# A change to a kernel

A Trainium2 kernel in raw Bass. Each change is traced through the code before it is run; then its result is given, and at the end why.

## The inputs

From the reference program:

~~~python
D_MODEL = 1024
BATCH = 1
SEQ = 256
DEPTH = 1
PLE_DIM = 256
EPS = 1e-6
RET_HEADS = 4
RET_DK = 128
RET_DV = 128
RET_CHUNK = 128
SWA_HEADS = 8
SWA_KV_HEADS = 2
SWA_GROUP = SWA_HEADS // SWA_KV_HEADS
SWA_HD = 64
WINDOW = 128
N_GROUPS = 4
EXPERTS_PER_GROUP = 8
N_EXPERTS = N_GROUPS * EXPERTS_PER_GROUP
EXPERT_FF = 256
TOP_K = 2
RET_QK = RET_HEADS * RET_DK
RET_V = RET_HEADS * RET_DV
SWA_Q = SWA_HEADS * SWA_HD
SWA_KV = SWA_KV_HEADS * SWA_HD
IN_SPLITS = (RET_QK, RET_QK, RET_V, RET_V, SWA_Q, SWA_KV, SWA_KV, D_MODEL, D_MODEL)
IN_WIDTH = sum(IN_SPLITS)
DEPTH_2 = 2
CTX_LEN = 256
GRID_W = 64
N_BRANCHES = 3
NA_HEADS = 8
NA_HEAD_DIM = 64
NA_WIDTH = NA_HEADS * NA_HEAD_DIM
NA_WIN_H = 8
NA_WIN_W = 16
GM_GROUPS = 4
GM_CHUNK = 128
GM_GROUP_DIM = 128
GM_WIDTH = GM_GROUPS * GM_GROUP_DIM
MLA_HEADS = 8
MLA_Q_RANK = 256
MLA_KV_RANK = 128
MLA_NOPE = 64
MLA_ROPE = 32
MLA_V = 64
MLA_QK = MLA_NOPE + MLA_ROPE
ROPE_AXIS_PAIRS = MLA_ROPE // 4
ROPE_THETA = 10000.0
def setup_inputs(seed=0):
    out = dict(first_inputs(seed))
    for name, value in second_inputs(seed + 1).items():
        if name != "x":
            out[name + "_2"] = value
    return out
def setup_inputs(seed=0):
    import zlib
    import numpy as np
    out = dict(_drawn_inputs(seed))
    spreads = {}
    factors = {'ret_gn_g': 3.67,
     'q_norm_g': 4.237,
     'k_norm_g': 4.325,
     'b_router_group': 3.081,
     'b_router_expert': 2.678,
     'ple_gate_norm_g': 8.0,
     'ple_norm_g': 6.32,
     'ctx_2': 3.168,
     'g_norm1_2': 8.0,
     'g_norm2_2': 5.313,
     'na_q_gain_2': 8.0,
     'na_k_gain_2': 8.0,
     'na_rpb_2': 43.308,
     'gm_ln_g_2': 8.0,
     'gm_ln_b_2': 8.0,
     'gm_b_s_2': 8.0,
     'mla_cq_gain_2': 8.0,
     'mla_ckv_gain_2': 8.0,
     'mla_w_uq_2': 2.936,
     'mla_q_gain_2': 8.0,
     'mla_k_gain_2': 8.0,
     'attn_sinks': 8.0}
    for name, (base, spread) in spreads.items():
        noise = np.random.default_rng([zlib.crc32(name.encode()), seed]).standard_normal(out[name].shape)
        drawn = base * np.exp(spread * noise) if base else spread * noise
        out[name] = jnp.asarray(drawn.astype(out[name].dtype))
    for name, factor in factors.items():
        out[name] = (out[name] * factor).astype(out[name].dtype)
    return out
~~~

## The kernel

This version passes the check below. Parts that the changes do not touch are left out, as marked.

~~~python
from contextlib import ExitStack
import numpy as np
import concourse.bass as bass
from concourse import mybir
F32 = mybir.dt.float32
F32R = mybir.dt.float32r
ALU = mybir.AluOpType
ACT = mybir.ActivationFunctionType
AX = mybir.AxisListType
P = 128
D = 1024
KD = D // P
S = 256
# ... lines 14 to 24 left out
MLA_H, MLA_QK, MLA_NOPE, MLA_ROPE, MLA_V = 8, 96, 64, 32, 64
FFN = 4 * D
HEADS = [h + kind * MLA_H for h in range(MLA_H) for kind in range(2)]
C1 = dict(rq=0, rk=512, rv=1024, rg=1536, sq=2048, sk=2560, sv=2688, gates=2816)
C2 = dict(k=0, v=512, ckv=1024, kr=1152, q=1184, u=1696, gv=2208, cq=2720, gates=2976)
# ... lines 30 to 43 left out
SLOT = 2048
CHUNK = 1024
BUFS = 3
FIRST = 2
# ... lines 48 to 55 left out
LANE = 32
LANES = P // LANE
# ... lines 58 to 64 left out
def experts_of(r):
    if r == 0:
        return list(range(LANES))
    first = LANES + 3 * (r - 1) - sum(x < r for x in TWO)
# ... lines 69 to 73 left out
class Plan:
    def __init__(self):
# ... lines 76 to 78 left out
        self.tiles = []
        self.tile_at = {}
        self.freed = {}
        self.read = {"act": 0, "dve": 0, "root": 0}
# ... lines 83 to 91 left out
        self.before = []
        self.last_on = {}
        self.held = {}
    def rotate(self, banks):
        self.banks = banks
        self.turn = len(self.tiles)
    def block(self, name, source, kt, cols):
        self.block_at[name] = len(self.blocks)
        self.blocks.append((name, source, kt, cols))
    def tile(self, name, reader, block=None, bank=None):
        at = len(self.tiles)
        if bank is None:
            bank = self.banks[(at - self.turn) % len(self.banks)]
        else:
            self.turn += 1
        self.bank_at[name] = bank
        self.before.append(self.last_on.get(bank))
        self.last_on[bank] = at
        self.tile_at[name] = at
        self.tiles.append((name, reader))
        self.read[reader] += 1
        self.freed[name] = (reader, self.read[reader])
        if block is not None:
            self.block_end[block] = ("tile", len(self.tiles))
    def chunk(self, block, k0, kn, c0, cn, end, tile):
        self.chunks.append((self.block_at[block], k0, kn, c0, cn))
        self.chunk_end.append(end)
        self.chunk_tile.append(tile)
        self.floors.append(self.floor)
        self.block_end[block] = ("chunk", len(self.chunks))
    def fm(self, names, source, reader, behind=None):
        for i in range(0, len(names), 2):
            n = min(2, len(names) - i)
            name = "w_" + names[i]
            self.block(name, source[:, i * P:(i + n) * P], KD, n * P)
            for j in range(n):
                self.tile(names[i + j], reader)
# ... lines 129 to 134 stand in the diff
        for c in range(2):
            for j in range(2):
                self.tile(names[2 * c + j], reader)
            self.chunk(name, 0, KD // 2, c * 2 * P, 2 * P, ("tile", len(self.tiles)), len(self.tiles))
    def fm_halves(self, names, source, reader, norm):
        a, b = names
        self.block("w_" + a, source, KD, 2 * P)
        self.tile(a + "_0", reader)
        self.tile(b + "_0", reader)
        self.tile(a + "_1", reader)
        self.chunk("w_" + a, 0, KD, 0, P, ("tile", len(self.tiles)), len(self.tiles))
        self.tile(norm + "_0", "act")
        self.tile(b + "_1", reader)
        self.chunk("w_" + a, 0, KD, P, P, ("tile", len(self.tiles)), len(self.tiles))
        self.tile(norm + "_1", "act")
    def tm(self, name, source, n_tiles, cols, reader):
        t0 = len(self.tiles)
        if cols < 512:
            self.block("w_" + name, source, KD, cols)
            for j in range(n_tiles):
                self.tile(f"{name}{j}", reader)
            self.chunk("w_" + name, 0, KD, 0, cols, ("tile", len(self.tiles)), len(self.tiles))
            return
        for hf in range(2):
            self.block(f"w_{name}{hf}", source[hf * 512:hf * 512 + 512, :], 4, cols)
        for j in range(n_tiles):
            self.tile(f"{name}{j}", reader)
        for q in range(4):
            if q < 3:
                self.parts += 1
            end = ("part", self.parts) if q < 3 else ("tile", len(self.tiles))
            self.chunk(f"w_{name}{q // 2}", 2 * (q % 2), 2, 0, cols, end, t0 if q < 3 else len(self.tiles))
    def fence(self):
        self.floor = len(self.tiles)
    def finish(self):
        need, last, land = [], 0, []
        for b, (name, *_) in enumerate(self.blocks):
# ... lines 172 to 177 left out
        for i, (b, *_) in enumerate(self.chunks):
# ... lines 179 to 182 left out
        self.split_by = [sum(n <= t for n in need) for t in range(len(self.tiles))]
def four(name, j0=0):
    return [f"{name}{j0 + j}" for j in range(4)]
def merge_blocks(plan, L, w_in, gates, w_o, T, behind=None):
    for b, w in enumerate(w_o):
        for hf in range(2):
# ... lines 189 to 193 left out
            plan.fm(four(f"{L}gate{b}{hf}"), w_in[:, c:c + 512], "act", behind if b == hf == 0 else None)
# ... lines 195 to 199 left out
def out_blocks(plan, L, w):
    if L == "A":
        plan.rotate((1, 2, 3))
    if L != "B0":
        plan.fm([f"{L}out{j}" for j in range(KD)], w, "dve")
        return
    plan.fm([f"{L}out{j}" for j in range(KD - 2)], w[:, 0:D - 2 * P], "dve")
    plan.fm_halves([f"{L}out{j}" for j in (KD - 2, KD - 1)], w[:, D - 2 * P:D], "dve", "B0n2")
NORM_SLOTS = (dict(q=(0, 1), cq=(2, 3), kr=(4, 5), gv=(6, 7), v=(8, 9)),
              dict(q=(0, 1), kr=(2, 3), gv=(4, 5), v=(6, 7)))
def norms_after(l, slot):
    return NORM_SLOTS[l].get(slot, ())
def make_plan(t):
    plan = Plan()
    plan.tile("n_mix", "act")
    w = t["w_in"]
    at = lambda name, n=512: w[:, C1[name]:C1[name] + n]
    plan.fm(four("sq"), t["w_sq"], "act")
    plan.fm(["sk", "svf"], at("sk", 2 * P), "act")
    plan.fm(four("rq"), at("rq"), "act", {j: [(f"hn1_{j}", "act")] + [("sv", "act")] * (j == 0) for j in range(3)})
    plan.rotate(tuple(range(ACC)))
    plan.fm(four("rk")[0:2], at("rk")[:, 0:2 * P], "act")
    plan.rotate((0, 1))
    plan.fm(four("rk")[2:4], at("rk")[:, 2 * P:4 * P], "act")
    plan.tm("rv", at("rv"), ST, 512, "act")
    plan.fm(four("rg"), at("rg"), "act", {j: [(f"ret_s{j}", "dve"), (f"ret_y{j}", "act")] for j in range(RET_H)})
    plan.rotate(tuple(range(2 * ACC)))
    merge_blocks(plan, "A", w, C1["gates"], [t["w_ret_o"], t["w_swa_o"]], S,
                 {0: [("ret_mean0", "dve"), ("ret_mean1", "dve")], 1: [("ret_var0", "root"), ("ret_var1", "root")]})
    out_blocks(plan, "A", t["w_out"])
# ... lines 230 to 232 left out
    plan.n_before_moe = len(plan.blocks)
# ... lines 234 to 236 left out
    plan.fm([f"pleg{j}" for j in range(8)], t["w_ple_gate"], "act")
    for l in range(2):
        L = f"B{l}"
        tok = 2 * S if l == 0 else S
        w = t["w_in_2"][l]
        at = lambda name, n=512: w[:, C2[name]:C2[name] + n]
        if l == 0:
            plan.tile(f"{L}n1", "act")
        def norm_tiles(slot):
            for i in norms_after(l, slot):
                plan.tile(f"{L}norm{i}", "act", None, 4 + i % 4)
        plan.fm(four(L + "k"), at("k"), "act")
        plan.fm(four(L + "q"), at("q"), "act")
# ... lines 250 to 256 stand in the diff
        plan.tm(L + "v", at("v"), 4, 512, "act")
        norm_tiles("v")
        plan.rotate((0, 1, 2, 3))
        plan.fm(four(L + "u"), at("u"), "act", {2: [(f"{L}mix{j}", "dve", None, 4 + j) for j in range(tok // P)]})
        plan.held[l] = dict(plan.last_on)
        plan.fence()
        plan.block(L + "uq", t["w_uq"][l], 2, MLA_H * P)
        plan.block(L + "ukv", t["w_ukv"][l], 1, MLA_H * (P + MLA_V))
        n = 2 * MLA_H
        def raw(i):
            plan.tile(f"{L}raw{i}", "dve", L + ("uq" if i < MLA_H else "ukv"))
        plan.rotate((4, 5, 6, 7))
        raw(HEADS[0])
        for at_head, i in enumerate(HEADS):
# ... lines 271 to 281 left out
        def up(g):
            plan.fm([f"{L}up{g * GT + j}" for j in range(GT)], t["ffn_w1"][l][:, g * D:g * D + D], "act")
        def down(g):
            w, names = t["ffn_w2"][l][g * D:g * D + D, :], [f"{L}down{g}_{j}" for j in range(KD)]
            if l or g < GROUPS_F - 1:
                plan.fm(names, w, "dve")
            else:
                plan.fm(names[0:KD - 2], w[:, 0:D - 2 * P], "dve")
# ... lines 290 to 297 left out
def program(nc, t, out):
    plan = make_plan(t)
    ctx = ExitStack()
    with ctx:
        def sb(name, shape, dtype=F32):
            return ctx.enter_context(nc.sbuf_tensor(name, shape, dtype))
        def views(name, shape, name_r, shape_r):
            place = ExitStack()
            whole = place.enter_context(nc.sbuf_tensor(name, shape, F32))
            place.close()
            return whole, sb(name_r, shape_r, F32R)
        def sem(name):
            return ctx.enter_context(nc.semaphore(name))
        X = sb("X", [P, KD, 2 * S])
        HXW, HX = views("HXW", [P, 4 * SLOT], "HX", [P, 2, KD, 2 * S])
        HHF, HLF, HH, HL = HXW[:, 0:2 * SLOT], HXW[:, 2 * SLOT:4 * SLOT], HX[:, 0, :, :], HX[:, 1, :, :]
        ring = sb("ring", [P, RING, SLOT])
        A, AR = views("A", [P, 16384], "AR", [P, 16384])
# ... lines 316 to 320 left out
        CST = sb("CST", [P, 3, P])
        VEC = sb("VEC", [P, N_VEC])
        LC = sb("LC", [P, N_LC])
        ROPE = sb("ROPE", [P, 2 * S + 2 * P])
        MOD = sb("MOD", [P, 2, 48, 2])
        MA = sb("MA", [P, 2, 2, KD])
        SM = sb("SM", [P, 320])
        JUNK = sb("JUNK", [P, D])
# ... lines 329 to 335 stand in the diff
            at = VEC_AT[name][0] + k
            return VEC[:, at:at + 1]
        def cut(at, n, w):
            return A[:, at:at + n * w].rearrange("p (n w) -> p n w", n=n)
        SG = cut(10240, 4, 512)
        NS = cut(4096, KD, 512)
        NS2 = cut(0, KD, 512)
        RQ, RK, RV, RG = cut(0, 4, S), cut(1024, 4, S), cut(2048, ST, 512), cut(3072, 4, S)
        QK, SV, YR, YS = cut(4096, 5, S), cut(5632, ST, P), cut(5888, 4, S), cut(6912, 4, S)
        SVF = TMP[:, 0, 0:S]
        RSM = cut(7936, 2, 384)
        BRET = BR[:, 0:1536].rearrange("p (h n) -> p h n", h=RET_H)
        BSWA = BR[:, 1536:3584].rearrange("p (h n) -> p h n", h=SWA_H)
        XN = cut(0, KD, S)
# ... lines 350 to 355 left out
        XS = cut(0, 2, KD * P).rearrange("p g (d n) -> p g d n", d=KD)
        YHI, YLO = AR[:, 2048:3072], AR[:, 3072:4096]
        HT = cut(4096, ST, D)
        GAT = cut(6144, 2 * ST, P).rearrange("p (g t) n -> p g t n", g=2)
        SCA = AR[:, 6656:7168].rearrange("p (b n) -> p b n", b=2)
        TW = cut(7168, 2, S)
        HID, HIDT = cut(7680, 2, S), cut(8192, 2, S)
        TG = A[:, 8704:8704 + P]
        LT = A[0:36, 8960:8960 + S]
        SC = cut(14336, 2, D)
# ... lines 366 to 380 left out
        RX, at = {}, 0
        for name, n in (("logits", 36 * ST), ("equal", 8 * ST), ("best", ST), ("gmax", ST), ("m1", ST), ("m2", ST),
# ... lines 383 to 385 left out
            RX[name] = A[:, 9728 + at:9728 + at + n]
# ... lines 387 to 389 left out
        BELOW = A[:, 9216:9728].rearrange("p (j e) -> p j e", j=GROUPS_O)
# ... lines 391 to 395 left out
        PL, NSC = cut(12288, KD, S), cut(14336, KD, S)
        WPLE = BR[:, 0:2 * D].rearrange("p (k n) -> p k n", k=2)
        PLT = [JUNK[:, 0:512], JUNK[:, 512:1024], TMP[:, 0, :], TMP[:, 1, :]]
        SQB = cut(9216, 2, S)
        SUM2 = cut(9728, 2, S)
# ... lines 401 to 406 left out
        tile_ready = sem("tile_ready")
# ... lines 408 to 427 left out
        lane_landed = [[sem(f"expert_lane{e}_pair{i}_landed") for i in range(NP)] for e in range(LANES - 1)]
# ... lines 429 to 454 left out
        c_between, silu_between = sem("c_loaded_between"), sem("silu_c_between")
        mw_landed = [sem(f"w_mod_landed{i}") for i in range(2)]
        stored = sem("stored")
        rope_key, rope_key_scaled = sem("rope_key_ready"), sem("rope_key_scaled")
        hn_done, gate_used, ml_done = sem("head_norm_done"), sem("gate_used"), sem("mla_done")
        router_group, router_exp, router_top = sem("router_group"), sem("router_exp"), sem("router_top")
        def lens(l):
            T = 2 * S if l == 0 else S
# ... lines 463 to 469 stand in the diff
        KRB, KRF, KRG, KRM = PS[:, 0, :], PS[:, 1, :], A[:, 10240:10752], A[:, 10752:11264]
        def part(at, n, T):
            return AR[:, at:at + n * T].rearrange("p (n w) -> p n w", n=n)
        def branch_parts(b, T):
            if T == S:
                hi = {0: 0, 1: 2048, 2: 0}[b]
                return part(hi, 4, T), part(hi + 1024, 4, T)
            return part({0: 0, 1: 4096, 2: 0}[b], 4, T), part({0: 2048, 1: 12288, 2: 2048}[b], 4, T)
# ... lines 478 to 491 left out
        def base_pair(m):
            return (A[:, 10240:16384], ring[:, :, :].rearrange("p a n -> p (a n)"), HXW[:, 0:6 * CHUNK], SCR[:, :]
# ... lines 494 to 496 left out
        def lane_weights(n, at):
            W, O = pair_lanes(n // 2), over_pair(n // 2)[:, n % 2 * CHUNK + at:n % 2 * CHUNK + at + 512]
            return [W[:, e, n % 2, at:at + 512] for e in range(LANES - 1)] + [O]
# ... lines 500 to 525 left out
        def softmax_buffers(L):
            if L == "A":
                return cut(8704, N_P, S), TMP[:, :, :].rearrange("p a (b n) -> p (a b) n", b=2)
            i = [b for b, *_ in plan.chunks].index(plan.block_at[f"w_{L}gate000"])
            return [SCR[:, at:at + 2 * CHUNK].rearrange("p (b n) -> p b n", b=N_P)
                    for at in (2 * CHUNK * ((i + 1) % BUFS), 2 * CHUNK * ((i + 2) % BUFS))]
        def first_chunk(L):
            return [b for b, *_ in plan.chunks].index(plan.block_at[f"w_{L}gate000"]) + 1
        def score_bank(u, L):
            return PS[:, 2 + u % 4 if L == "A" else u % 4, :]
        def turned_bank(u, L):
            return PS[:, 6, u % 2 * S:u % 2 * S + S] if L == "A" else PS[:, 4 + u % 2, :]
        def value_bank(pair, L):
            return PS[:, 7 if L == "A" else 6 + pair % 2, :]
# ... lines 540 to 574 left out
        def mla_units(l):
            b = lens(l)
            return dense_units(lambda h, c: b["MQ"][0:P if c < S else MLA_QK, h, c:c + P],
                               lambda h, c, n: b["MK"][0:P if c < S else MLA_QK, h, c:c + n],
                               b["MV"], b["YM"], b["T"], None)
# ... lines 580 to 592 left out
        block = ctx.enter_context(nc.Block())
        @block.sync
        def _(sp):
# ... lines 596 to 613 left out
            sp.dma_start(A[:, 14336:14336 + 2 * D], t["c_rows"]).then_inc(loaded_c, 16)
            for dst, src in ((BR[:, 0:t["mask1"].shape[1]], t["mask1"]),
                             (BIAS_R, t["b_r"]), (ROPE[:, :], t["rope"])):
# ... lines 617 to 626 left out
            def load_fourth(m):
                sp.dma_start(over_pair(m).rearrange("p (h n) -> p h n", h=2), t["w_exp"][LANES - 1, m]
# ... lines 629 to 664 left out
        @block.gpsimd
        def _(gp):
# ... lines 667 to 698 left out
            gp.wait_ge(ml_done, 2 * MLA_H)
# ... lines 700 to 712 left out
        @block.tensor
        def _(pe):
            ph = [0]
            c = dict(squares=0, summed=0, normed=0, evac=0, hn=0, ml=0, unit=0, merged=0, chunk=0, branch=0)
# ... lines 717 to 725 left out
            def open_tile(name):
                before = plan.before[plan.tile_at[name]]
                if before is not None:
                    reader, count = plan.freed[plan.tiles[before][0]]
                    pe.wait_ge(freed[reader], count)
                return bank_of(name)
            def weights(name):
                n = plan.block_at[name]
                _, _, kt, cols = plan.blocks[n]
                pe.wait_ge(landed[n % RING], 16 * (n // RING + 1))
                return ring[:, n % RING, 0:kt * cols].rearrange("p (k n) -> p k n", k=kt)
            def fm(W, tile, c0, M, rhs, kt, T):
                bank = open_tile(tile)
                for k in range(kt):
                    mm = pe.matmul(bank[0:M, 0:T], W[:, k, c0:c0 + M], rhs(k), start=(k == 0), stop=(k == kt - 1))
                mm.then_inc(tile_ready, 1)
            def split_weights():
                i = c["chunk"]
                c["chunk"] += 1
# ... lines 745 to 747 left out
                (wh, wl), (xh, xl) = w, x
                pe.matmul(bank, wh, xh, start=start, stop=False, skip_group_check=skip)
                pe.matmul(bank, wh, xl, start=False, stop=False, skip_group_check=skip)
                return pe.matmul(bank, wl, xh, start=False, stop=stop, skip_group_check=skip)
            def fm3(tile, T, x=None):
                bank = open_tile(tile)
                W = split_weights()
# ... lines 755 to 760 stand in the diff
                W = [split_weights() for _ in tiles]
                for k in range(KD):
                    pe.wait_ge(normed, waits.pop(0))
                    for bank, w in zip(banks, W):
                        mm = product(bank[:, 0:T], [part[:, k, :] for part in w], (HH[:, k, 0:T], HL[:, k, 0:T]),
                                     k, k == 0, k == KD - 1)
                        if k == KD - 1:
                            mm.then_inc(tile_ready, 1)
            def norm_half(tile, sq, h, n):
                bank, at = open_tile(tile), slice(h * S, h * S + S)
# ... lines 771 to 776 left out
            def last_halves(names, x, norm, sq):
                W = [split_weights() for _ in names]
                def half(j, h):
                    bank, at = open_tile(f"{names[j]}_{h}"), slice(h * S, h * S + S)
                    for k in range(KD):
                        hi, lo = x(k)
                        mm = product(bank[:, 0:S], [part[:, k, :] for part in W[j]], (hi[:, at], lo[:, at]), k,
# ... lines 784 to 790 left out
            def first_halves(tiles, norm, sq):
                banks, W = [], []
                for h in range(2):
                    at = slice(h * S, h * S + S)
                    for k in range(KD):
# ... lines 796 to 798 left out
                        if h == 0 and k == 0:
                            banks = [open_tile(tile) for tile in tiles]
                            W = [split_weights() for _ in tiles]
                        for bank, w in zip(banks, W):
                            mm = product(bank[:, at], [part[:, k, :] for part in w], (HH[:, k, at], HL[:, k, at]), k,
# ... lines 804 to 807 left out
            def context_half(tile):
                bank, W = open_tile(tile), split_weights()
                opened.append((bank, W))
                pe.wait_ge(ctx_split, KD)
                for k in range(KD):
                    product(bank[:, S:2 * S], [part[:, k, :] for part in W], (HH[:, k, S:2 * S], HL[:, k, S:2 * S]), k,
                            k == 0, k == KD - 1, True)
            def other_half(tiles):
                for k in range(KD):
                    pe.wait_ge(normed, waits.pop(0))
                    for bank, w in opened:
                        mm = product(bank[:, 0:S], [part[:, k, :] for part in w], (HH[:, k, 0:S], HL[:, k, 0:S]), k,
# ... lines 820 to 822 left out
            def tm3(name, n, cols):
                banks = [open_tile(f"{name}{j}") for j in range(n)]
                for q in range(4):
                    W = split_weights()
                    for j in range(n):
                        at = slice(j * P, j * P + P)
                        for kk in range(2):
                            k = 2 * q + kk
                            mm = product(banks[j][:, 0:cols], (HH[:, k, at], HL[:, k, at]),
                                         [w[:, kk, :] for w in W], k, k == 0, k == KD - 1)
# ... lines 833 to 836 left out
            def tm3_small(name, n, cols, bias=None):
                W = split_weights()
                for j in range(n):
                    at = slice(j * P, j * P + P)
                    bank = open_tile(f"{name}{j}")
                    for k in range(KD):
                        if waits:
                            pe.wait_ge(normed, waits.pop(0))
                        mm = product(bank[:, 0:cols], (HH[:, k, at], HL[:, k, at]), [w[:, k, :] for w in W], k,
# ... lines 846 to 849 left out
            def norm_sums(tile, n, sq, T, lhs=None):
                bank = open_tile(tile)
# ... lines 852 to 856 left out
            def norm_tail(tile, sq, T):
                bank = open_tile(tile)
# ... lines 859 to 870 left out
            def head_sums(name, T):
                bank = open_tile(name)
# ... lines 873 to 875 left out
            def attention_steps(units, L):
# ... lines 877 to 880 left out
                def scores(p):
# ... lines 882 to 892 left out
                    bias_first = L != "A"
# ... lines 894 to 904 left out
                def turn(p):
                    if p0 + p >= 1:
                        pe.wait_ge(pt_copied, u0 + 2 * p)
                    if L == "A":
                        pe.wait_ge(probs, u0 + 2 * p + 2)
                    for u in (2 * p, 2 * p + 1):
# ... lines 911 to 914 left out
                        if L != "A":
                            mm.then_inc(pt_ready, 1)
                    if L == "A":
                        mm.then_inc(pt_ready, 2)
                def values(p):
                    bank = value_bank(p0 + p, L)
                    pe.wait_ge(pt_copied, u0 + 2 * p + 2)
                    if L == "A" and p:
# ... lines 923 to 944 left out
            def merge(L, n, T, first=0):
                for b in range(n):
                    yh, yl = branch_parts(b, T)
                    for hf in range(2):
# ... lines 949 to 951 left out
                        for j in range(4):
                            bank = open_tile(f"{L}o{b}{hf}{j}")
                            if j % 2 == 0:
                                W = split_weights()
                            at = slice((j % 2) * P, (j % 2) * P + P)
                            for k in range(4):
# ... lines 958 to 960 left out
                                mm = product(bank[:, 0:T], [w[:, k, at] for w in W], (yh[:, k, :], yl[:, k, :]), k,
# ... lines 962 to 965 left out
            def project_out(L, T, behind=lambda j: None):
                banks = [open_tile(f"{L}out{j}") for j in range(FIRST)]
                W = [split_weights() for _ in range(FIRST)]
                for k in range(KD):
                    c["merged"] += 1
                    pe.wait_ge(merged_split, c["merged"])
                    for bank, w in zip(banks, W):
# ... lines 973 to 990 left out
            for j in range(4):
# ... lines 992 to 994 left out
                if j == 0:
                    bank = open_tile("sv")
# ... lines 997 to 1002 left out
            band_scores, band_turn, band_values = attention_steps(swa_units(), "A")
# ... lines 1004 to 1006 left out
            def ret_scores(hd):
                if hd == 0:
                    pe.wait_ge(freed["act"], plan.freed["rv1"][1])
                bank = open_tile(f"ret_s{hd}")
# ... lines 1011 to 1013 left out
            def ret_values(hd):
                bank = open_tile(f"ret_y{hd}")
# ... lines 1016 to 1021 left out
            for p, name in enumerate(BANDS):
# ... lines 1023 to 1040 left out
            for j in range(2):
                pe.matmul(open_tile(f"ret_mean{j}"), ONES, yr[:, j * 512:j * 512 + 512], start=True, stop=True
# ... lines 1043 to 1045 left out
            for j in range(2):
                bank = open_tile(f"ret_var{j}")
# ... lines 1048 to 1052 left out
            merge("A", 2, S, 4)
            def router_product(k):
                pe.wait_ge(router_lo, k + 2)
                bank = bank_of("router") if k else open_tile("router")
# ... lines 1057 to 1060 left out
            project_out("A", S, lambda j: router_product(j - 3) if j >= 3 else None)
            def token_sums():
                bank = open_tile("n_ffn")
# ... lines 1064 to 1104 left out
            bank = open_tile("logits")
# ... lines 1106 to 1135 left out
            def gate_up(b):
                if b:
                    pe.wait_ge(hid_copied, b)
                for q in range(4):
# ... lines 1140 to 1142 left out
                    for kk in range(2):
                        k = 2 * q + kk
                        W = lane_weights(n, kk * 512)
                        for h in range(LANES):
                            at = h * LANE
                            mm = pe.matmul(GU[h * LANE:h * LANE + LANE, :], XS[:, b % 2, k, at:at + LANE],
                                           W[h], start=(k == 0), stop=(k == KD - 1),
                                           tile_position=(0, h * LANE))
# ... lines 1151 to 1158 left out
            def down(b, half):
# ... lines 1160 to 1165 left out
                for f in range(FT):
# ... lines 1167 to 1169 left out
                    W = lane_weights(n, half * 512)
                    if half and f == FT - 1:
                        mm.then_inc(moe_used, 1)
                    for h in range(LANES):
                        mm = pe.matmul(YB[half][h * LANE:h * LANE + LANE, :],
                                       HIDT[:, b % 2, f * P + h * LANE:f * P + h * LANE + LANE],
                                       W[h], start=(f == 0), stop=(f == FT - 1),
                                       tile_position=(0, h * LANE))
# ... lines 1178 to 1220 left out
            for l in range(2):
# ... lines 1222 to 1233 left out
                def item_sums(slot):
                    for i in norms_after(l, slot):
                        _, sq, lhs, _, _ = items[i]
                        bank = open_tile(f"{L}norm{i}")
                        for k, x in enumerate(sq):
                            c["hn"] += 1
                            pe.wait_ge(hn_sq, c["hn"])
                            mm = pe.matmul(bank[:, 0:x.shape[-1]], lhs, x, start=(k == 0), stop=(k == len(sq) - 1))
                        mm.then_inc(tile_ready, 1)
                def project(name, T, n=4):
                    for j in range(n):
                        fm3(f"{L}{name}{j}", T)
                    item_sums(name)
                def mix_products():
                    pe.wait_ge(gv_ready, l + 1)
                    for q in range(T // P):
                        bank = open_tile(f"{L}mix{q}")
                        for g in range(GM_G):
                            mm = pe.matmul(bank[:, g * P:g * P + P], b["GV"][:, q, g * P:g * P + P],
                                           LC[:, LC_WS + g * P:LC_WS + g * P + P], start=True, stop=True)
                        mm.then_inc(tile_ready, 1)
                if l:
                    first_halves([f"{L}k{j}" for j in range(FIRST)], f"{L}n1", ns(512))
                else:
                    other_half(halves)
                for j in range(FIRST, 4):
                    fm3(f"{L}k{j}", 512)
# ... lines 1261 to 1267 stand in the diff
                item_sums("v")
                for j in range(4):
                    fm3(f"{L}u{j}", T)
                    if j == 2:
                        mix_products()
                n_items = [3, 3 + len(norm_items(0))][l] + 4 + 4 * T // 512
                steps = attention_steps(na_units(l), L)
                pe.wait_ge(hn_done, n_items)
                pe.wait_ge((bias_loaded, bias1_loaded)[l], 16)
                for p in range(2):
                    for u in (2 * p, 2 * p + 1):
                        reader, count = plan.freed[plan.tiles[plan.held[l][u]][0]]
                        pe.wait_ge(freed[reader], count)
# ... lines 1281 to 1284 left out
                Wq, Wk = weights(L + "uq"), weights(L + "ukv")
                def raw(i):
                    bank, hd = open_tile(f"{L}raw{i}"), i % MLA_H
                    if i < MLA_H:
# ... lines 1289 to 1294 left out
                pe.matmul(KRB, KR_AT, b["KR"], start=True, stop=True).then_inc(rope_key, 1)
                raw(HEADS[0])
                for n, i in enumerate(HEADS):
                    if n + 1 < 2 * MLA_H:
                        raw(HEADS[n + 1])
                    if n == 0:
                        pe.wait_ge(rope_key_scaled, 2 * l + 1)
                        pe.matmul(KRF, FOLD, KRM, start=True, stop=True).then_inc(rope_key, 1)
                    Ti = T if i < MLA_H else 512
                    bank = open_tile(f"{L}ss{i}")
                    pe.wait_ge(ml_sq, c["ml"] + n + 1)
                    pe.matmul(bank[:, 0:Ti], ONES[0:MLA_QK, :], SQ[0:MLA_QK, n % 2, 0:Ti], start=True, stop=True
# ... lines 1307 to 1311 left out
                c["ml"] += 2 * MLA_H
                for j in range(4):
                    bank = open_tile(f"{L}mv{j}")
                    pe.matmul(bank, b["CKV"][:, 0, j * P:j * P + P],
                              Wk[:, 0, MLA_H * P:MLA_H * P + 512], start=True, stop=True
# ... lines 1317 to 1319 left out
                attention(steps, T // P * MLA_H // 2,
# ... lines 1321 to 1349 left out
        @block.scalar
        def _(act):
            ph = [0]
            c = dict(step=0, squares=0, rstd=0, hn=0, hnr=0, ml=0, unit=0, gate=0, x=0, chunk=0, scaled=0, merged=0)
# ... lines 1354 to 1362 left out
            def split(name, most=10 ** 6):
                while c["chunk"] < min(plan.split_by[plan.tile_at[name]], most):
                    i = c["chunk"]
                    c["chunk"] += 1
# ... lines 1367 to 1377 left out
            def inverse_root(name, r, inv, T, M=P, split_first=True):
# ... lines 1379 to 1381 left out
                act.activation(r, bank_of(name)[0:M, 0:T], ACT.Ln, bias=VEC[0:M, 0:1], scale=inv
# ... lines 1383 to 1398 left out
            def norm_high(T, shift=None, where=NS, behind={}):
                for k in range(KD):
                    if k in behind:
                        behind[k]()
                    for st in range(T // S):
# ... lines 1404 to 1406 left out
                        if shift is None:
                            act.activation(HH[:, k, at], where[:, k, at], ACT.Copy).then_inc(norm_hi, 1)
                        else:
                            act.activation(HH[:, k, at], where[:, k, at], ACT.Identity, bias=shift(st, k)
                                           ).then_inc(norm_hi, 1)
            def norm_halves(norm, names, before, where, shift):
# ... lines 1413 to 1431 left out
                for h, at in enumerate((first, second)):
                    for k in range(KD):
# ... lines 1434 to 1441 left out
                        act.activation(HH[:, k, at], where[:, k, at], ACT.Identity, bias=shift(h, k)).then_inc(norm_hi, 1)
            def evacuate(name, dst, func=ACT.Copy, M=P, T=512):
                act.activation(dst, bank(name)[0:M, 0:T], func).then_inc(freed["act"], 1)
# ... lines 1445 to 1470 left out
            def attention(units, L, merge_next=False):
# ... lines 1472 to 1476 left out
                if merge_next:
                    for j in range(4):
                        evacuate(f"{L}mv{j}", lens(int(L[1]))["MV"][:, j, :])
# ... lines 1480 to 1491 left out
            def merge(L, ys, Y, T):
# ... lines 1493 to 1497 left out
                for b in range(n):
                    for hf in range(2):
# ... lines 1500 to 1507 left out
                        for j in range(4):
                            split(f"{L}gate{b}{hf}{j}")
                            if hf == 0:
                                if L == "A" and b == 0:
# ... lines 1512 to 1517 left out
                            evacuate(f"{L}gate{b}{hf}{j}", SG[:, j, 0:T], ACT.Sigmoid, T=T)
# ... lines 1519 to 1524 left out
            for j in range(4):
                evacuate(f"sq{j}", QK[:, j, :], T=S)
# ... lines 1527 to 1530 left out
            evacuate("sk", QK[:, 4, :], T=S)
            evacuate("svf", SVF, T=S)
            ln_exp()
            act.wait_ge(freed["act"], plan.freed["sk"][1])
            for j in range(4):
# ... lines 1536 to 1539 left out
                evacuate(f"rq{j}", RQ[:, j, :], T=S)
# ... lines 1541 to 1544 left out
                if j == 0:
                    evacuate("sv", SV.rearrange("p t n -> p (t n)"), T=S)
            c["hn"] = 3
            for j in range(2):
                evacuate(f"rk{j}", RK[:, j, :], T=S)
            band_expo, band_copy, band_store = attention_steps(swa_units(), "A")
# ... lines 1551 to 1553 left out
            for p, name in enumerate(BANDS):
                if name == "rv":
                    for j in range(ST):
                        evacuate(f"rv{j}", RV[:, j, :])
                else:
                    evacuate(name, (RK if name[1] == "k" else RG)[:, int(name[2]), :], T=S)
# ... lines 1560 to 1591 left out
            merge("A", [YR, YS], BR[:, 0:KD * S].rearrange("p (k n) -> p k n", k=KD), S)
# ... lines 1593 to 1655 left out
            def context_high(k0):
                for k in range(k0, k0 + KD // 2):
                    act.wait_ge(ctx_scaled, k + 1)
                    act.activation(HH[:, k, S:2 * S], NSC[:, k, :], ACT.Identity, bias=MOD[:, 0, k, 1:2]
# ... lines 1660 to 1690 left out
            first = c["chunk"]
# ... lines 1692 to 1702 left out
            for j in range(8):
# ... lines 1704 to 1707 left out
                evacuate(name, SG[:, j % 4, 0:S], ACT.Sigmoid, T=S)
                if j:
                    norm_square(j - 1, lambda k: X[:, k, 0:S], lambda k: NS[:, k, 0:S], lambda k: f"pleg{k}")
            for l in range(2):
# ... lines 1712 to 1722 left out
                source = four("k") + [f"q{j}" for j in range(2 * S // T - 1, 4, 2 * S // T)] + ["cq1", "ckv0"]
                def square_items(slot):
                    for i in norms_after(l, slot):
                        act.wait_ge(freed["act"], plan.freed[L + source[i]][1])
# ... lines 1727 to 1735 left out
                def project(name, dst, T, n=4, func=ACT.Copy):
                    for j in range(n):
                        if j == n - 1:
                            square_items(name)
                        evacuate(f"{L}{name}{j}", dst[:, j, :], func, T=T)
                    root_items(name)
                project("k", b["NK"], 512)
                project("q", b["NQ"], T)
# ... lines 1744 to 1750 stand in the diff
                    evacuate(f"{L}gv{j}", b["GV"][:, j, :], ACT.Gelu)
                root_items("gv")
                act.wait_ge(gv_stats, l + 1)
                mv = SM[:, 40:40 + 2 * (T // P)].rearrange("p (t s) -> p t s", s=2)[:, :, 1]
                rs = SM[:, 56:56 + T // P]
                step(act.activation(rs, mv, ACT.Ln, bias=EPS_COL))
                act.activation(rs, rs, ACT.Exp, scale=-0.5).then_inc(gv_rstd, 1)
                square_items("v")
                for j in range(4):
                    evacuate(f"{L}v{j}", b["NV"][:, j, :])
                root_items("v")
                project("u", b["U"], T, func=ACT.Gelu)
# ... lines 1763 to 1766 left out
                def square(n):
                    i = HEADS[n]
                    Ti = T if i < MLA_H else 512
                    M = MLA_QK if i < MLA_H else MLA_NOPE
                    if n == 1:
                        act.wait_ge(rope_key_scaled, 2 * l + 1)
                        act.activation(SQ[MLA_NOPE:MLA_QK, 1, :], KRB[MLA_NOPE:MLA_QK, :], ACT.Square)
                    act.activation(SQ[0:M, n % 2, 0:Ti], bank(f"{L}raw{i}")[0:M, 0:Ti], ACT.Square).then_inc(ml_sq, 1)
                square(0)
                for n, i in enumerate(HEADS):
                    if n + 1 < 2 * MLA_H:
                        square(n + 1)
                    Ti = T if i < MLA_H else 512
                    if n >= 2:
                        act.wait_ge(ml_done, c["ml"] + n - 1)
                    inverse_root(f"{L}ss{i}", R[:, n % 2, 0:Ti], 1.0 / MLA_QK, Ti).then_inc(ml_rstd, 1)
                c["ml"] += 2 * MLA_H
                attention(mla_units(l), L, True)
                next_phase()
                merge(L, [b["YN"], b["U"], b["YM"]], b["Y"], T)
# ... lines 1787 to 1799 left out
                def up(g):
                    for j in range(GT):
# ... lines 1802 to 1807 left out
                        evacuate(name, relu, ACT.Relu, T=T)
# ... lines 1809 to 1820 left out
        @block.vector
        def _(dve):
            ph = [0]
            c = dict(step=0, squares=KD, rstd=0, scaled=0, hn=0, ml=0, unit=0, merged=0, merged_hi=0, branch=0, normed=0, x=0, chunk=0, nh=0,
# ... lines 1825 to 1834 left out
            def split(name, most=10 ** 6):
                while c["chunk"] < min(plan.split_by[plan.tile_at[name]], most):
                    c["chunk"] += 1
                    dve.wait_ge(hi_done, c["chunk"])
                    src, hi, lo = chunk_views(c["chunk"] - 1)
# ... lines 1840 to 1863 left out
            def norm_split(T, gain, shift=None, where=NS):
# ... lines 1865 to 1870 left out
                def rest(st, k):
# ... lines 1872 to 1874 left out
                    if shift is None:
                        ins = dve.tensor_tensor(HL[:, k, at], where[:, k, at], HH[:, k, at], ALU.subtract)
                    else:
                        ins = dve.scalar_tensor_tensor(out=HL[:, k, at], in0=where[:, k, at], scalar=shift(st, k),
                                                       in1=HH[:, k, at], op0=ALU.add, op1=ALU.subtract)
                    ins.then_inc(normed, 1)
                for i, part in enumerate(parts):
# ... lines 1882 to 1924 left out
            def merge(L, ys, Y, T):
# ... lines 1926 to 1931 left out
                for b in range(n):
# ... lines 1933 to 1942 left out
                    for hf in range(2):
# ... lines 1944 to 1954 left out
                        for j in range(4):
# ... lines 1956 to 1973 left out
                            if L == "A" and not last or L == "B0" and last:
                                modulate_next(0)
                merged_rest(7)
            def route():
# ... lines 1978 to 1982 left out
                def tiles(name, n):
# ... lines 1984 to 1992 left out
                def first_of_max(out, v, m, n):
                    step(dve.tensor_reduce(m, v, AX.X, ALU.max))
                    step(dve.tensor_tensor(tiles("equal", n), v, per_tile(m, n), ALU.is_equal))
                    step(dve.tensor_tensor(tiles("equal", n), tiles("equal", n), priority(n), ALU.mult))
                    step(dve.tensor_reduce(RX["best"], tiles("equal", n), AX.X, ALU.max))
                    step(dve.tensor_tensor(out, tiles("equal", n), per_tile(RX["best"], n), ALU.is_equal))
                group, e8 = tiles("group", N_GROUPS), tiles("e8", PER_GROUP)
                first_of_max(group, lg[:, :, 0:N_GROUPS], RX["gmax"], N_GROUPS)
                dve.tensor_tensor(tiles("gsub", N_GROUPS), lg[:, :, 0:N_GROUPS], per_tile(RX["gmax"], N_GROUPS),
# ... lines 2002 to 2007 left out
                first, second = tiles("first", PER_GROUP), tiles("second", PER_GROUP)
# ... lines 2009 to 2011 left out
                first_of_max(second, tiles("rest", PER_GROUP), RX["m2"], PER_GROUP)
                dve.tensor_tensor(RX["dist"], RX["m2"], RX["m1"], ALU.subtract).then_inc(router_top, 1)
                for i, one in enumerate((first, second)):
# ... lines 2015 to 2126 left out
            for name, dim in (("qn_g", SWA_D), ("naq_0", NA_D), ("naq_1", NA_D), ("mq_0", MLA_QK), ("mq_1", MLA_QK)):
# ... lines 2128 to 2130 left out
            for j, name in enumerate(four("sq") + ["sk", "svf"]):
# ... lines 2132 to 2134 left out
            for i, x in enumerate(hn1_items):
# ... lines 2136 to 2145 left out
            band_maxima, band_normalise = attention_steps(swa_units(), "A")
# ... lines 2147 to 2193 left out
            merge("A", [YR, YS], YA, S)
# ... lines 2195 to 2251 left out
            def context_rest(k0, k1):
                dve.wait_ge(ctx_scaled, KD)
                for k in range(k0, k1):
                    dve.wait_ge(ctx_high, k + 1)
                    dve.scalar_tensor_tensor(out=HL[:, k, S:2 * S], in0=NSC[:, k, :], scalar=MOD[:, 0, k, 1:2],
                                             in1=HH[:, k, S:2 * S], op0=ALU.add, op1=ALU.subtract).then_inc(ctx_split, 1)
# ... lines 2258 to 2295 left out
            split("n_pleg", c["chunk"] + 2)
# ... lines 2297 to 2310 left out
            for l in range(2):
# ... lines 2312 to 2334 left out
                def norm_halves(norm, names, tile, where, n, l_next, shift_tile):
# ... lines 2336 to 2344 left out
                    def rest(h, k):
# ... lines 2346 to 2348 left out
                        dve.scalar_tensor_tensor(out=HL[:, k, at], in0=where[:, k, at],
                                                 scalar=MOD[:, l_next, shift_tile + k, h:h + 1], in1=HH[:, k, at],
# ... lines 2351 to 2386 left out
                def project(name, n=4):
                    for j in range(n):
                        split(f"{L}{name}{j}")
                    scale_items(name)
                project("k")
                project("q")
                project("cq", 2)
                project("ckv", 1)
                project("kr", 1)
# ... lines 2396 to 2436 left out
                def head(i):
                    return b["MQ"][:, i, :] if i < MLA_H else b["MK"][:, i - MLA_H, :]
                def scale(n):
                    i = HEADS[n]
                    Ti = T if i < MLA_H else 512
                    name = f"{L}raw{i}"
                    dve.wait_ge(ml_sq, c["ml"] + n + 1)
                    if i < MLA_H:
                        dve.scalar_tensor_tensor(out=head(i)[:, 0:Ti], in0=bank(name)[:, 0:Ti], scalar=vec(f"mq_{l}"),
                                                 in1=TURN[:, 0:Ti], op0=ALU.mult, op1=ALU.mult
# ... lines 2447 to 2450 left out
                def normalise_head(n):
                    i = HEADS[n]
                    Ti = T if i < MLA_H else 512
# ... lines 2454 to 2458 left out
                dve.scalar_tensor_tensor(out=KRM, in0=KRB, scalar=vec(f"mk_{l}"), in1=TURN, op0=ALU.mult, op1=ALU.mult
# ... lines 2460 to 2464 left out
                for n in range(2 * MLA_H):
                    if n + 1 < 2 * MLA_H:
                        scale(n + 1)
                    normalise_head(n)
                c["ml"] += 2 * MLA_H
                attention(mla_units(l), L, True)
                next_phase()
                merge(L, [b["YN"], b["U"], b["YM"]], b["Y"], T)
# ... lines 2473 to 2534 left out
def constants():
# ... lines 2536 to 2559 left out
    tok = np.arange(S)
    freqs = (f(10000.0) ** (-np.arange(8, dtype=f) / f(8))).astype(f)
    rope = np.zeros((P, 2 * S + 2 * P), f)
    rope[0:MLA_QK, 0:2 * S] = 1.0
    for axis, place in enumerate((tok // GRID_W, tok % GRID_W)):
        ang = place.astype(f)[None, :] * freqs[:, None]
        for half in range(2):
            r = MLA_NOPE + 16 * axis + 8 * half
# ... lines 2568 to 2575 stand in the diff
    return cst, mask1, iota, rope
def window_bias(rpb):
    q, k = np.arange(S)[:, None], np.arange(S)[None, :]
    dr = k // GRID_W - q // GRID_W + 7
    cq, ck = q % GRID_W, k % GRID_W
    dc = np.clip(ck - cq, -(WIN_W - 1), WIN_W - 1) + WIN_W - 1
    c0 = np.clip(cq - WIN_W // 2, 0, GRID_W - WIN_W)
    inside = (ck >= c0) & (ck < c0 + WIN_W)
    out = np.where(inside[None], rpb[:, dr, dc], np.float32(NEG))
    return out.reshape(NA_H, ST, P, S).transpose(2, 1, 0, 3).reshape(P, -1)
def layout(i):
    f = np.float32
    i = {k: np.asarray(v) for k, v in i.items()}
    cst, mask1, iota, rope = constants()
# ... lines 2590 to 2593 left out
    other = MLA_NOPE + (np.arange(MLA_ROPE) ^ 8)
# ... lines 2595 to 2605 left out
    ukv = i["mla_w_ukv_2"].reshape(2, P, MLA_H, MLA_NOPE + MLA_V)
    nope = np.concatenate([ukv[..., :MLA_NOPE], np.zeros((2, P, MLA_H, P - MLA_NOPE), f)], axis=3)
    ukv = np.concatenate([nope.reshape(2, P, -1), ukv[..., MLA_NOPE:].reshape(2, P, -1)], axis=2)
# ... lines 2609 to 2615 left out
    return dict(
        xT=i["x"][0].T, ctxT=i["ctx_2"][0].T, pT=i["p"][0, 0].T, vec=np.concatenate(vec, axis=1), cst=cst,
        rope=rope, mask1=mask1, iota=iota, lc=lc, na_bias=np.stack([window_bias(i["na_rpb_2"][l]) for l in range(2)]),
# ... lines 2619 to 2628 left out
        gm_w_o=i["gm_w_o_2"], w_uq=with_other(i["mla_w_uq_2"].reshape(2, 2 * P, MLA_H, MLA_QK)).reshape(2, 2 * P, -1), w_ukv=ukv, mla_w_o=i["mla_w_o_2"], w_out_2=i["w_out_2"],
# ... lines 2630 to 2641 left out
~~~

## The check

Each version is built for the chip and then run in the instruction-level simulator with its race detector on. The run must end, and the outputs must be finite and agree with the reference within bounds. A version can fail by a data race, a semaphore race, a deadlock, NaN or inf, wrong values, a read of memory that it has not written, or a refusal by the build. The simulator fills memory that was never written with NaN and refuses most reads of bytes that still belong to an earlier tile. The race detector takes semaphore waits and drains, with what follows from them, as order. Queue order serves between TensorE's matmuls and transposes, except in the row-tile case below; on another engine it does not order a compute instruction's write after an earlier compute instruction's read, whatever the distance. It also counts as data races, when nothing orders them, two engines on one PSUM bank and 32-partition quadrant, reads included; two matmuls from different row tiles of one tiling mode into one bank and quadrant; and two Pool instructions in which different Q7 cores both read or both write the same 16 partitions, the cores being counted from each operand's start partition. A wait on an engine's compute instruction covers its earlier compute instructions. Most reads of SBUF or PSUM bytes last written under another tensor's name are refused, padding included.

## Change 1, to the kernel above

~~~diff
--- before.py
+++ after.py
@@ -129,6 +129,12 @@
                 self.chunk(name, 0, KD, j * P, P, ("tile", len(self.tiles)), len(self.tiles))
                 for extra in (behind or {}).get(i + j, []):
                     self.tile(*extra)
+    def fm_whole(self, split, whole, source, reader):
+        name = "w_" + split
+        self.block(name, source, KD, 2 * P)
+        self.tile(split, reader)
+        self.chunk(name, 0, KD, 0, P, ("tile", len(self.tiles)), len(self.tiles))
+        self.tile(whole, reader, name)
     def fm_half(self, names, source, reader):
         name = "w_" + names[0]
         self.block(name, source, KD // 2, 4 * P)
@@ -250,7 +256,7 @@
         norm_tiles("q")
         plan.fm([L + "cq0", L + "cq1"], at("cq", 256), "act")
         norm_tiles("cq")
-        plan.fm([L + "ckv0", L + "kr0"], at("ckv", 256), "act")
+        plan.fm_whole(L + "ckv0", L + "kr0", at("ckv", 256), "act")
         norm_tiles("kr")
         plan.tm(L + "gv", at("gv"), tok // P, 512, "act")
         norm_tiles("gv")
@@ -329,7 +335,7 @@
         IDS = sb("IDS", [P, GROUPS_O], mybir.dt.int32)
         PS = ctx.enter_context(nc.psum_tensor("PS", [P, 8, 512], F32))
         IDENT, ONES, BLK = CST[:, 0, :], CST[:, 1, :], CST[:, 2, :]
-        TURN, KR_AT, FOLD = ROPE[:, 0:2 * S], ROPE[0:MLA_ROPE, 2 * S:2 * S + P], ROPE[:, 2 * S + P:2 * S + 2 * P]
+        TURN, KR_AT, FOLD = ROPE[:, 0:2 * S], ROPE[:, 2 * S:2 * S + P], ROPE[:, 2 * S + P:2 * S + 2 * P]
         EPS_COL = VEC[:, 0:1]
         NM, SUM, RIN, MX, ESINK = (SM[:, 8 * i:8 * i + N_STAT] for i in range(5))
         def vec(name, k=0):
@@ -463,7 +469,7 @@
             return dict(
                 T=T, NQ=cut(0, 4, T), NK=cut(2048, 4, 512), NV=cut(4096, 4, 512), YN=cut(6144, 4, T),
                 U=cut(8192, 4, T), GV=cut(10240, T // P, 512), CQ=cut(12288, 2, T), CKV=cut(13312, 1, 512),
-                KR=A[0:MLA_ROPE, 13824:14336], YM=cut(14336, 4, T), MQ=cut(0, MLA_H, T), MV=cut(4096, 4, 512),
+                KR=A[:, 13824:14336], YM=cut(14336, 4, T), MQ=cut(0, MLA_H, T), MV=cut(4096, 4, 512),
                 MK=BR[:, :].rearrange("p (h n) -> p h n", h=MLA_H),
                 BIAS=BR[:, :].rearrange("p (t h n) -> p t h n", t=ST, h=NA_H),
                 Y=BR[:, 0:KD * T].rearrange("p (k n) -> p k n", k=KD))
@@ -755,6 +761,15 @@
                 for k in range(KD):
                     rhs = x(k) if x else (HH[:, k, 0:T], HL[:, k, 0:T])
                     mm = product(bank[:, 0:T], [w[:, k, :] for w in W], rhs, k, k == 0, k == KD - 1)
+                mm.then_inc(tile_ready, 1)
+            def rope_key_parts(tile, block):
+                bank, W = open_tile(tile), weights(block)
+                H = [x.bitcast(F32) for x in (HH, HL)]
+                terms = [(W[:, k, P:P + MLA_ROPE], x[:, k, :]) for k in range(KD) for x in H]
+                for i, (w, x) in enumerate(terms):
+                    at = i % LANES * MLA_ROPE
+                    mm = pe.matmul(bank[at:at + MLA_ROPE, :], w, x, start=i < LANES, stop=i >= len(terms) - LANES,
+                                   tile_position=(0, at))
                 mm.then_inc(tile_ready, 1)
             def fm3_first(tiles, T):
                 banks = [open_tile(tile) for tile in tiles]
@@ -1261,7 +1276,8 @@
                 project("q", T)
                 project("cq", T, 2)
                 project("ckv", 512, 1)
-                project("kr", 512, 1)
+                rope_key_parts(L + "kr0", f"w_{L}ckv0")
+                item_sums("kr")
                 tm3(L + "gv", T // P, 512)
                 item_sums("gv")
                 tm3(L + "v", 4, 512)
@@ -1744,7 +1760,7 @@
                 project("cq", b["CQ"], T, 2)
                 evacuate(L + "ckv0", b["CKV"][:, 0, :])
                 square_items("kr")
-                evacuate(L + "kr0", b["KR"], M=MLA_ROPE)
+                evacuate(L + "kr0", b["KR"])
                 root_items("kr")
                 square_items("gv")
                 for j in range(T // P):
@@ -2568,8 +2584,9 @@
             rope[r:r + 8, 0:S] = np.cos(ang)
             rope[r + MLA_ROPE:r + MLA_ROPE + 8, 0:S] = (2 * half - 1) * np.sin(ang)
     r = np.arange(MLA_ROPE)
-    rope[r, 2 * S + MLA_NOPE + r] = 1.0
-    rope[r ^ 8, 2 * S + MLA_QK + r] = 1.0
+    for g in range(LANES):
+        rope[MLA_ROPE * g + r, 2 * S + MLA_NOPE + r] = 1.0
+        rope[MLA_ROPE * g + (r ^ 8), 2 * S + MLA_QK + r] = 1.0
     for i in range(2):
         for o in range(2):
             rope[MLA_NOPE + MLA_ROPE * i + r, 2 * S + P + MLA_NOPE + MLA_ROPE * o + r] = 1.0
~~~

### Trace

1. The diff, in order.
- `fm_whole`: new planner call. One ring block of `KD * 2P` = 2048 elements, a tile `split` with one chunk, and a tile `whole` tied to the block, with no chunk.
- `make_plan`: `ckv0`/`kr0` use `fm_whole`, so each B layer has one chunk fewer and the same tiles.
- `KR_AT`: 32 partitions become 128.
- `KR`: A columns 13824:14336, now all 128 partitions.
- `rope_key_parts`: 16 matmuls straight from the ring, in four column tiles of the `kr0` bank.
- PE sequence: `project("kr", 512, 1)` becomes `rope_key_parts` plus `item_sums("kr")`.
- ACT: `kr0` is evacuated at full height.
- `constants`: the two placement matrices in `rope` are repeated for four partition groups.

2. Tile order. The plan gives `ckv0`, `kr0`, then `norm_tiles("kr")`. PE runs `project("ckv", 512, 1)`, `rope_key_parts`, `item_sums("kr")`. `NORM_SLOTS` has no `ckv` entry, so the sums inside that project are empty. One `tile_ready` increment comes from `kr0`, on the last matmul. Tile counts, bank rotation and `freed` counts are as before. This agrees.

3. Does a missing chunk shift the engines apart? PE advances `c["chunk"]` in `split_weights`, once for `ckv0` and not at all for `kr0`. ACT and DVE both advance to `plan.split_by[plan.tile_at[name]]`, built from the same chunk list. DVE's remaining `project("kr", 1)` calls `split(f"{L}kr0")`, which is only a target; it may advance later chunks and needs none of its own. `first_chunk` and `softmax_buffers` look their index up with `.index(plan.block_at[...])`, so the changed phase modulo `BUFS` = 3 follows into both buffers. No printed chunk constant remains stale.

4. Is the ring slot freed too early? `chunk` sets `block_end` to a chunk, but the later `self.tile(whole, reader, name)` overwrites it with `("tile", len(self.tiles))`, the completion of `kr0`. That form already appears for `uq` and `ukv`, through `raw`. `kr0` follows `ckv0` on PE, whose `split_weights` waits for the split; those split reads therefore precede the free too. The lines of `finish` and of the loader that consume `block_end` are left out; the printed bookkeeping names the last reader correctly.

5. Can PE's new wait be met wrongly? `weights` waits `landed[n % RING]` for `16 * (n // RING + 1)`. The next load into that slot follows the block's end, hence follows `kr0`, hence follows this wait. No later increment can stand in for the right one. The load itself depends on the previous occupant of the slot, not on `kr0`, so no cycle appears there.

6. Are the right columns read? `at("ckv", 256)` covers 1024 to 1279. Block columns 128:160 are input columns 1152 to 1183: `kr=1152` up to `q=1184`. `W` is `[128, 8, 256]`, so `W[:, k, P:P + MLA_ROPE]` is `[128, 32]`, F32 from `ring`. The split path has separate hi and lo views beside `src`; their location is left out, but `softmax_buffers` places chunk buffers in SCR. Raw weights in place fit that design.

7. The moving operand. `HH` and `HL` are views of `HX`, F32R, and `bitcast(F32)` keeps the 4-byte width and the tensor `HX`; it does not switch to the name `HXW`. `x[:, k, :]` is `[128, 512]`. `ckv0` reads the same 512 columns of the same eight k through `fm3` just before, after the normed waits of the first tiles. All bytes are written, in both layers. Each matmul has F32 on both sides.

8. Accumulation by hand. `terms` has 16 entries: i=0 is HH k=0, i=1 HL k=0, i=2 HH k=1, i=3 HL k=1. Their outputs start at partitions 0, 32, 64, 96, each with `start`. At i=4, HH k=2 adds at partition 0; i=9 is HL k=4 at 32; i=12 to 15 are HH and HL for k=6 and 7, with `stop`. Each group has four terms. Four groups are open at once in one bank: does one `start` erase another's bits? The Trainium skill's PSUM page says the cleared region on trn2 is the bank times the 32-partition quadrants written. M=32 keeps each clear in its own quadrant, so none is lost.

9. Tile legality and races. `tile_position=(0, at)` agrees with operands starting at SBUF partition 0 and outputs at `at`. All rows are used, so these are column tiles of one row tile, not different row tiles. The passing `gate_up` likewise writes `GU[h * LANE:...]` at `(0, h * LANE)` with 128 contraction rows. The Trainium skill's tensor engine page states that matmuls start and complete in program order, so the increment on i=15 covers the other three quadrants. An output of 512 fp32 fills exactly one bank.

10. Evacuation. `evacuate(L + "kr0", b["KR"])` defaults to M=P, T=512: `[128, 512]` to `[128, 512]`, all four quadrants written. `open_tile` waits for the bank's previous reader, so the ACT read of that reader cannot meet the new writes.

11. New bytes: partitions 32 to 127 of A 13824:14336. Who else uses them? `CKV` ends at 13824 and `YM` starts at 14336. `PL` spans 12288 to 14336 and finishes before the B projections; the lo part of branch 1 in layer 0 spans the same range at full height, later in merge. Those operands include partitions 0 to 31, so orders already needed for the old KR also cover the taller one. Is any user confined to upper partitions? None is printed; lines 366 to 380 and 478 to 491 are left out.

12. The consumer: `pe.matmul(KRB, KR_AT, b["KR"], ...)` has K=128 on both sides, M=128, N=512. Rows 32g+r now hold four partial sums. The loop puts 1.0 at `(32g + r, 64 + r)` and `(32g + (r ^ 8), 96 + r)`, so KRB sums all four at the two wanted places. The last column is 96+31=127. FOLD begins in the next 128 columns and TURN lies in 0:512, so neither is touched. The host array starts as zeros and the whole ROPE is loaded.

13. Values. The old product was wh·xh + wh·xl + wl·xh; the new one is w·xh + w·xl with unsplit F32 weights, which keeps the formerly dropped wl·xl. Regrouping changes only rounding. No coefficient is lost or doubled: each (k, part) occurs once.

14. The riskiest new access is the raw ring read for `kr0`, closed by the `weights` wait and by `self.tile(whole, reader, name)`, which retains the slot. Next are the four open groups, closed by quadrant separation. Remaining doubt lies in the unseen parts of `finish` and in unseen users of A. No printed line leads to a fault, so the forecast is a pass.

Verdict before the run: it passes the check (chance of passing: 85 in 100).

### Result

The version passed the check. It also gave the right result on a Trainium2 chip.

## Why change 1 passed

A near version read memory that it had not written, or went out of bounds:

~~~text
RuntimeError: Attempt to read data for sbuf tensor HXW (id: 7) accessed memory that's potentially conflicting with
  - HX (line 309, 
~~~

From that version to this one:

~~~diff
--- before.py
+++ after.py
@@ -765,5 +765,5 @@
             def rope_key_parts(tile, block):
                 bank, W = open_tile(tile), weights(block)
-                H = [x.rearrange("p (k n) -> p k n", k=KD) for x in (HHF, HLF)]
+                H = [x.bitcast(F32) for x in (HH, HL)]
                 terms = [(W[:, k, P:P + MLA_ROPE], x[:, k, :]) for k in range(KD) for x in H]
                 for i, (w, x) in enumerate(terms):
~~~

The easiest place to break was the name under which the split activations are read. `views` lays `HXW` (F32) and `HX` (F32R) over the same bytes. The last writers before `kr0` are `act.activation(HH[:, k, at], ...)` and the DVE writes to `HL[:, k, ...]`, and `HH` and `HL` are slices of `HX`.

The ring weights are F32, so an F32 moving operand is wanted. `H = [x.bitcast(F32) for x in (HH, HL)]` changes the dtype but keeps the tensor `HX`. The near version read `HHF` and `HLF`, which are `HXW[:, 0:2 * SLOT]` and `HXW[:, 2 * SLOT:4 * SLOT]`: the same 4096 words each, under the other name. Its message names exactly this pair, a read of `HXW` conflicting with `HX`. The deciding rule is the check's own: most reads of bytes last written under another tensor's name are refused, and this one was. The near version on a chip: not run.

The four accumulation groups in one bank hold because each `bank[at:at + MLA_ROPE, :]` is its own 32-partition quadrant, and the Trainium skill's PSUM page says `start` clears bits per bank and quadrant written. `KR_AT` then sums the four quadrants, 32 rows each, with the repeated ones. The raw weights stay in the ring until `kr0` is done, through `self.tile(whole, reader, name)`.

The trace in hindsight. The forecast was right. Step 7 decided it: `bitcast` leaves the operand under `HX`, which is just what the near version lost. Step 8 closed the other real risk; its indices recount correctly (16 terms, four per quadrant, i=9 being `HL` with k=4 at partition 32).

Step 14 ranked the raw ring read as riskiest; the near run shows the operand's name was the place that actually broke.

Steps 4, 6 and 11 rested partly on left-out lines: `finish` and the loader, where the split copies lie, and unseen users of `A`. The pass settles them for this simulator run, and the separate chip result shows right values there.

To carry over. When a matmul is moved to another dtype over buffers that have two overlaid tensor names, check which name last wrote the bytes, and whether the new view (a `bitcast` or the other tensor) keeps that name.
